# A change to a kernel

A Trainium2 kernel in Tile for eight cores. Each change is traced through the code before it is run; then its result is given, and at the end why.

## The inputs

From the reference program:

~~~python
D_MODEL = 1024
BATCH = 1
SEQ = 1024
DEPTH = 2
N_A_LAYERS = DEPTH // 2
N_B_LAYERS = DEPTH - N_A_LAYERS
CHUNK = 128
GMLP_WIDTH = 2 * D_MODEL
GMLP_GROUPS = 8
N_HEADS = 16
HEAD_DIM = D_MODEL // N_HEADS
D_FF = 4 * D_MODEL
Q_BLOCK = 128
MOD_INIT = 0.5
EPS = 1e-6
kernel_name = "yoco_gmlp_stickbreaking_hybrid"
_drawn_inputs = setup_float32
def setup_float32(seed: int = 0) -> dict:
    key = jax.random.key(0)
    ks = jax.random.split(key, 20)
    D = D_MODEL
    W = GMLP_WIDTH
    def nrm(k, shape, s):
        return jax.random.normal(k, shape, jnp.float32) * s
    return {
        "x": nrm(ks[0], (BATCH, SEQ, D), 1.0),
        "c": nrm(ks[1], (BATCH, D), 1.0),
        "mod_w": nrm(ks[2], (DEPTH, D, 6 * D), MOD_INIT * D ** -0.5),
        "mod_b": nrm(ks[3], (DEPTH, 6 * D), 0.02),
        "norm_g": 1.0 + nrm(ks[4], (DEPTH, 2, D), 0.02),
        "mlp_w_up": nrm(ks[5], (DEPTH, D, D_FF), D ** -0.5),
        "mlp_w_down": nrm(ks[6], (DEPTH, D_FF, D), D_FF ** -0.5),
        "a_w_in": nrm(ks[7], (N_A_LAYERS, D, 2 * W), D ** -0.5),
        "a_v_norm_g": 1.0 + nrm(ks[8], (N_A_LAYERS, W), 0.02),
        "a_w_spatial": nrm(ks[9], (N_A_LAYERS, GMLP_GROUPS, CHUNK, CHUNK), CHUNK ** -0.5),
        "a_b_spatial": 1.0 + nrm(ks[10], (N_A_LAYERS, GMLP_GROUPS, CHUNK), 0.02),
        "a_w_out": nrm(ks[11], (N_A_LAYERS, W, D), W ** -0.5),
        "kv_mod_w": nrm(ks[12], (D, 2 * D), MOD_INIT * D ** -0.5),
        "kv_mod_b": nrm(ks[13], (2 * D,), 0.02),
        "kv_norm_g": 1.0 + nrm(ks[14], (D,), 0.02),
        "kv_w": nrm(ks[15], (D, 2 * D), D ** -0.5),
        "k_norm_g": 1.0 + nrm(ks[16], (HEAD_DIM,), 0.02),
        "b_w_q": nrm(ks[17], (N_B_LAYERS, D, D), D ** -0.5),
        "q_norm_g": 1.0 + nrm(ks[18], (N_B_LAYERS, HEAD_DIM), 0.02),
        "b_w_out": nrm(ks[19], (N_B_LAYERS, D, D), D ** -0.5),
    }
def setup_float32(seed=0):
    import zlib
    import numpy as np
    out = dict(_drawn_inputs(seed))
    spreads = {}
    factors = {'norm_g': 2.775,
     'a_v_norm_g': 8.0,
     'a_b_spatial': 7.583,
     'kv_mod_b': 6.496,
     'kv_norm_g': 8.0,
     'k_norm_g': 8.0,
     'q_norm_g': 8.0}
    for name, (base, spread) in spreads.items():
        noise = np.random.default_rng([zlib.crc32(name.encode()), seed]).standard_normal(out[name].shape)
        drawn = base * np.exp(spread * noise) if base else spread * noise
        out[name] = __import__('jax').numpy.asarray(drawn.astype(out[name].dtype))
    for name, factor in factors.items():
        out[name] = (out[name] * factor).astype(out[name].dtype)
    return out
def setup_inputs():
    return {k: jnp.asarray(v).astype(jnp.bfloat16) for k, v in setup_float32(0).items()}
~~~

## The kernel

This version passes the check below.

~~~python
from contextlib import ExitStack
import concourse.bass as bass
from concourse import mybir
from concourse.masks import make_identity
ACT = mybir.ActivationFunctionType
ALU = mybir.AluOpType
ENG = mybir.EngineType
BF = mybir.dt.bfloat16
F16 = mybir.dt.float16
F32 = mybir.dt.float32
G = [list(range(8))]
EPS = 1e-6
ALL8 = ("core_a", "core_b", "hbm")
def input_shard_spec():
    return {
        "mlp_w_up": (None, None, ALL8),
        "mlp_w_down": (None, ALL8, None),
        "a_w_spatial": (None, ALL8, None, None),
        "a_b_spatial": (None, ALL8, None),
        "a_v_norm_g": (None, ALL8),
        "a_w_out": (None, ALL8, None),
        "b_w_q": (None, None, ALL8),
        "b_w_out": (None, ALL8, None),
    }
def kernel(tc, ins, outs):
    nc = tc.nc
    out = outs[0]
    pid = nc.sync.partition_id()
    with ExitStack() as es:
        const = es.enter_context(tc.sbuf_pool(name="const", bufs=1))
        wp = es.enter_context(tc.sbuf_pool(name="wp", bufs=1))
        act = es.enter_context(tc.sbuf_pool(name="act", bufs=2))
        mwp_stack = ExitStack()
        mwp = mwp_stack.enter_context(tc.sbuf_pool(name="mwp", bufs=1))
        pp = es.enter_context(tc.psum_pool(name="pp", bufs=4))
        pa = es.enter_context(tc.psum_pool(name="pa", bufs=2))
        def dep(inst, on, sync):
            kind = mybir.DependencyClass.Sync if sync else mybir.DependencyClass.NoSync
            tc.add_manual_dep(inst.ins, on.ins.name,
                              mybir.DependencyInfo(kind, mybir.DependencyReason.DATA), reason="order")
        def rows128(ap):
            return ap.rearrange("(k p) -> k p", p=128)
        def kp(ap):
            return ap.rearrange("(k p) c -> p k c", p=128)
        mw, modb = {}, {}
        def load_mod(i, src, bsrc, n, off, gate=None, pool=mwp, tag=None):
            mw[i] = pool.tile([128, 8, 128 * n], BF, name=f"mw{i}", tag=tag or f"mw{i}")
            modb[i] = const.tile([8, 128], BF, name=f"modb{i}")
            d = nc.sync.dma_start(out=mw[i][:], in_=kp(src)[:, :, bass.ds(pid * (128 * n) + off, 128 * n)])
            if gate is not None:
                dep(d, gate, True)
            nc.sync.dma_start(out=modb[i][0:n, :], in_=rows128(bsrc[bass.ds(pid * (128 * n) + off, 128 * n)]))
        cvec = const.tile([8, 128], BF, name="cvec")
        vec = const.tile([34, 128], BF, name="vec")
        vec2 = const.tile([32, 128], BF, name="vec2")
        xrow = act.tile([128, 4, 1024], BF, name="xrow", tag="hk", bufs=1)
        xr = const.tile([128, 1024], BF, name="xr")
        w_in = wp.tile([128, 8, 512], BF, name="w_in")
        w_in_d = kp(ins["a_w_in"][0, :, :])
        ws = const.tile([128, 128], BF, name="ws")
        bsp = const.tile([128, 128], BF, name="bsp")
        def load_x(eng, n):
            eng.dma_start(out=xrow[:, 2 * n:2 * n + 2, :],
                          in_=ins["x"][0, 256 * n:256 * n + 256, :].rearrange("(n p) d -> p n d", p=128))
        nc.scalar.dma_start(out=cvec[:], in_=rows128(ins["c"][0, :]))
        load_x(nc.scalar, 0)
        nc.scalar.dma_start(out=vec[32:34, :], in_=rows128(ins["a_v_norm_g"][0, :]))
        nc.scalar.dma_start(out=vec[0:32, :], in_=rows128(ins["norm_g"][:, :, :].flatten()))
        nc.vector.memset(vec2[:], 0.0)
        up, dn = {}, {}
        wqkv = wo = None
        for l in range(1):
            up[l] = wp.tile([128, 8, 512], BF, name=f"up{l}")
            dn[l] = wp.tile([128, 4, 1024], BF, name=f"dn{l}")
        w_out = wp.tile([128, 2, 1024], BF, name="w_out")
        def load_up(l, gate):
            if l == 1:
                up[l] = wp.tile([128, 8, 512], BF, name=f"up{l}")
            dep(nc.sync.dma_start(out=up[l][:], in_=kp(ins["mlp_w_up"][l, :, :])), gate, True)
        def load_dn(l, gate):
            if l == 1:
                dn[l] = wp.tile([128, 4, 1024], BF, name=f"dn{l}")
            dep(nc.sync.dma_start(out=dn[l][:], in_=kp(ins["mlp_w_down"][l, :, :])), gate, True)
        def load_qkv(gate):
            nonlocal wqkv, wo
            t = wp.tile([128, 4096], BF, name="wqkvo", tag="w_in")
            w = wqkv = t[:, 0:3072].rearrange("p (k c) -> p k c", k=8)
            wo = t[:, 3072:4096]
            dep(nc.sync.dma_start(out=w[:, :, 256:384], in_=kp(ins["b_w_q"][0, :, :])), gate, True)
            kvd = kp(ins["kv_w"][:, :])
            for s in range(2):
                nc.sync.dma_start(out=w[:, :, 128 * s:128 * s + 128],
                                  in_=kvd[:, :, bass.ds(pid * 128 + 1024 * s, 128)])
            nc.sync.dma_start(out=wo, in_=ins["b_w_out"][0, :, :])
        ident = const.tile([128, 128], BF, name="ident")
        make_identity(nc, ident[:])
        ident16 = const.tile([128, 128], F16, name="ident16")
        onesD = const.tile([128, 128], BF, name="onesD")
        nc.vector.memset(onesD[:], 1.0 / 1024)
        bones = const.tile([128, 128], BF, name="bones")
        nc.vector.memset(bones[:], 0.0)
        for e in range(2):
            nc.vector.memset(bones[64 * e:64 * e + 64, 64 * e:64 * e + 64], 1.0 / 64)
        def mask(name, dt, op, fill, base, cm):
            t = const.tile([128, 128], dt, name=name)
            nc.gpsimd.memset(t[:], 0.0 if fill else 1.0)
            nc.gpsimd.affine_select(out=t[:], in_=t[:], compare_op=op, fill=fill, base=base,
                                    pattern=[[-cm, 128]], channel_multiplier=cm)
            return t
        tri = mask("tri", BF, ALU.is_ge, 0.0, 0, 1)
        tric = mask("tric", BF, ALU.is_gt, 0.0, 0, -1)
        keepb = mask("keepb", BF, ALU.is_gt, 0.0, 0, -1)
        keep = mask("keep", F16, ALU.is_gt, 0.0, 0, -1)
        nc.gpsimd.tensor_copy(ident16[:], ident[:])
        epsb = const.tile([128, 1], F32, name="epsb")
        nc.vector.memset(epsb[:], EPS)
        mhalf = const.tile([128, 4], F32, name="mhalf")
        nc.gpsimd.memset(mhalf[:], -0.5)
        def ps_mm(dtype=F32, shape=(128, 512)):
            return pp.tile(list(shape), dtype, name="mm")
        def ps_az(dtype=F32, shape=(128, 512)):
            return pa.tile(list(shape), dtype, name="az", bufs=3)
        chain = [None]
        def exchange(dst, src, stream, **word):
            reducing = "reduce" in word
            with tc.collective(replica_groups=G, shared_outs=[dst], shared_ins=[src] if reducing else [],
                               sems=1, stream=stream) as cc:
                inc = cc.remote_dma_broadcast_einops(dst, src, remote_sem=cc.sems[0], **word)
                cc.wait_inc(cc.sems[0], inc, acquire=[dst], acquire_for_writing=[src] if reducing else [])
            if chain[0] is not None:
                dep(cc.last_trigger, chain[0], False)
            chain[0] = cc.last_trigger
            return cc.last_trigger
        def allgather(dst, src, stream):
            return exchange(dst, src, stream, repeat="R p f -> S p R f")
        def rscatter(dst, src, stream):
            return exchange(dst, src, stream, reduce="R p (S a) f -> S p (a f)", op=ALU.add, sizes={"S": 8})
        def alltoall(dst, src, stream):
            return exchange(dst, src, stream, rearrange="R p S f -> S p R f")
        gemv_last = [None, None]
        def gemv(*groups):
            tot = sum(n for _, n in groups)
            i0 = groups[0][0]
            ps = ps_az(F32, (128, 8))
            o = 0
            for i, n in groups:
                for b in range(n):
                    for k in range(8):
                        nc.tensor.matmul(ps[:, o + b:o + b + 1], mw[i][:, k, 128 * b:128 * b + 128], cT[:, k:k + 1],
                                         start=(k == 0), stop=False)
                    nc.tensor.matmul(ps[:, o + b:o + b + 1], modb[i][0:n, :], ident[0:n, b:b + 1],
                                     start=False, stop=True)
                o += n
            return gather_vectors(ps, groups, tot, i0)
        def gather_vectors(ps, groups, tot, i0):
            mine = const.tile([128, tot], F32, name=f"mm_{i0}")
            gemv_last[0] = nc.vector.tensor_copy(mine[:], ps[:, 0:tot])
            every = const.tile([128, 8, tot], F32, name=f"me_{i0}")
            gemv_last[1] = allgather(every[:], mine[:], "s")
            def vectors():
                res, o = [], 0
                for i, n in groups:
                    if len(groups) == 1:
                        flat = every[:].rearrange("p r b -> p (r b)")
                    else:
                        t = const.tile([128, 8, n], F32, name=f"mv_{i}")
                        nc.vector.tensor_copy(t[:], every[:, :, o:o + n])
                        flat = t[:].rearrange("p r b -> p (r b)")
                    res += [flat[:, 8 * v:8 * v + 8] for v in range(n)]
                    o += n
                return res
            return vectors
        c32 = const.tile([128, 8, 32], BF, name="c32")
        nc.vector.memset(c32[:], 0.0)
        sel = const.tile([128, 1], BF, name="sel")
        nc.vector.memset(sel[:], 0.0)
        for j in range(4):
            nc.vector.memset(sel[32 * j:32 * j + 1, :], 1.0)
        def gemv_rows(*groups):
            hls = []
            for i, n in groups:
                ps = ps_az()
                for kk in range(2):
                    for j in range(4):
                        nc.tensor.matmul(ps[32 * j:32 * j + 32, 0:128 * n], c32[:, 4 * kk + j, :], mw[i][:, 4 * kk + j, :],
                                         start=(kk == 0), stop=(kk == 1), skip_group_check=True)
                hl = act.tile([128, 2, 512], BF, name="mhl", tag="relu")
                nc.scalar.copy(hl[:, 0, 0:128 * n], ps[:, 0:128 * n])
                nc.vector.tensor_tensor(hl[:, 1, 0:128 * n], ps[:, 0:128 * n], hl[:, 0, 0:128 * n], ALU.subtract)
                hls.append(hl)
            def columns():
                tot = sum(n for _, n in groups)
                i0 = groups[0][0]
                ps = ps_az(F32, (128, 8))
                o = 0
                for (i, n), hl in zip(groups, hls):
                    for b in range(n):
                        for m in range(2):
                            nc.tensor.matmul(ps[:, o + b:o + b + 1], hl[:, m, 128 * b:128 * b + 128], sel[:],
                                             start=(m == 0), stop=False)
                        nc.tensor.matmul(ps[:, o + b:o + b + 1], modb[i][0:n, :], ident[0:n, b:b + 1],
                                         start=False, stop=True)
                    o += n
                return gather_vectors(ps, groups, tot, i0)
            return columns
        def scaled(dst_name, sc, g):
            a = const.tile([128, 8], F32, name=dst_name)
            nc.vector.scalar_tensor_tensor(a[:], sc, 1.0, g, ALU.add, ALU.mult)
            return a[:]
        xT = []
        pending = {0: [], 1: []}
        def absorb(h, count=8):
            todo, pending[h] = pending[h][:count], pending[h][count:]
            for kind, t, k0, nk in todo:
                x = xT[h][:, k0:k0 + nk, :].rearrange("p k f -> p (k f)")
                if kind == "fold":
                    nc.vector.tensor_tensor(x, x, t, ALU.add)
                else:
                    ps = ps_mm()
                    for r in range(8):
                        nc.tensor.matmul(ps[:, 0:64 * nk], ident[:], t[:, r, :], start=(r == 0), stop=(r == 7))
                    nc.vector.tensor_tensor(x, x, ps[:, 0:64 * nk], ALU.add)
        def rsqrt_act(dst, src, scale):
            nc.scalar.activation(dst, src, ACT.Ln, scale=scale, bias=epsb[:])
            nc.scalar.activation(dst, dst, ACT.Exp, scale=-0.5)
        def lnexp():
            nc.scalar.preload_act_table_set("natural_log_exp_and_others")
        nst = {}
        def norm_a(h, a=None):
            absorb(h)
            sq = act.tile([128, 8, 64], BF, name="nsq", bufs=1)
            nc.scalar.activation(sq[:], xT[h][:], ACT.Square)
            xa = None
            if a is not None:
                xa = act.tile([128, 8, 64], F32, name="nxa", bufs=1)
                nc.vector.tensor_tensor(xa[:], xT[h][:], a.unsqueeze(2).to_broadcast([128, 8, 64]), ALU.mult)
            nst[h] = sq, xa
        def norm_b(h, s=None, split=False):
            sq, xa = nst[h]
            ps = ps_mm(F32, (128, 64))
            for k in range(8):
                nc.tensor.matmul(ps[:], onesD[:], sq[:, k, :], start=(k == 0), stop=(k == 7))
            rstd = act.tile([128, 64], F32, name="nrstd")
            rsqrt_act(rstd[:], ps[:], 1.0)
            own = act.tile([128, 8, 64], BF, name="nown")
            every = act.tile([128, 8, 512], BF, name="nall")
            step = 4 if split else 8
            rb = rstd[:].unsqueeze(1).to_broadcast([128, step, 64])
            for k in range(0, 8, step):
                ks = slice(k, k + step)
                if s is None:
                    nc.vector.tensor_tensor(own[:, ks, :], xT[h][:, ks, :], rb, ALU.mult)
                else:
                    nc.vector.tensor_tensor(xa[:, ks, :], xa[:, ks, :], rb, ALU.mult)
                    nc.vector.tensor_tensor(own[:, ks, :], xa[:, ks, :],
                                            s[:, ks].unsqueeze(2).to_broadcast([128, step, 64]), ALU.add)
                trig = allgather(every[:, :, 64 * k:64 * k + 64 * step], own[:, ks, :].rearrange("p k f -> p (k f)"),
                                 "CDEF"[2 * h + k // 4] if split else "AB"[h])
            return every, trig
        cnt = [0]
        def evict_scaled(dst, ps, g, on_act=True):
            cnt[0] += 1
            if on_act:
                return nc.scalar.activation(dst, ps, ACT.Copy, scale=g)
            return nc.vector.tensor_scalar(dst, ps, g, None, ALU.mult)
        def rf(t):
            return t.rearrange("p (r f) -> p r f", r=8)
        def project(h, lhs, rhss, gate, pieces=(8,), a2a=False, hooks={}, streams=None,
                    on_act=True, split_last=False):
            n = len(rhss)
            last, k0, p = None, 0, 0
            if not isinstance(a2a, tuple):
                a2a = (a2a,) * len(pieces)
            part = act.tile([128, 4096], BF, name="part")
            if any(a2a):
                recv = act.tile([128, 4096], BF, name="recv", tag="hT", bufs=1)
            def piece(t, k0, nk):
                return t[:, 512 * k0:512 * (k0 + nk)].rearrange("p (s f) -> p s f", s=8)
            lead = {1: 1, 2: 3, 4: 2}[n]
            tiles8 = {}
            def matmuls(k, i0, i1):
                if split_last and k == 7:
                    tiles8[k] = ps_mm(F32, (128, 256)), ps_mm(F32, (128, 256))
                    for c in range(2):
                        for i in range(n):
                            nc.tensor.matmul(tiles8[k][c][:], lhs(i, k), rhss[i][:, 256 * c:256 * c + 256],
                                             start=(i == 0), stop=(i == n - 1))
                    return
                if i0 == 0:
                    tiles8[k] = ps_mm()
                for i in range(i0, i1):
                    nc.tensor.matmul(tiles8[k][:], lhs(i, k), rhss[i], start=(i == 0), stop=(i == n - 1))
            for k in range(8):
                if lead == 1:
                    matmuls(k, 0, n)
                elif k < lead:
                    for kk in range(lead if k == 0 else 0):
                        matmuls(kk, 0, n - 1)
                    matmuls(k, n - 1, n)
                else:
                    matmuls(k, 0, n)
                ps = tiles8.pop(k)
                nk, kk = pieces[p], k - k0
                src = piece(part, k0, nk)
                dst, g = src[:, :, 64 * kk:64 * kk + 64], gate[:, k:k + 1]
                if split_last and k == 7:
                    quarters = [q[:].rearrange("p (r f) -> p r f", r=4) for q in ps]
                    nc.vector.tensor_scalar(dst[:, 0:4, :], quarters[0], g, None, ALU.mult)
                    nc.scalar.activation(dst[:, 4:8, :], quarters[1], ACT.Copy, scale=g)
                else:
                    evict_scaled(dst, rf(ps[:]), g, k in on_act if isinstance(on_act, tuple) else on_act and cnt[0] % 2 == 0)
                if kk == nk - 1:
                    stream = streams[p] if streams else "AB"[h]
                    if a2a[p]:
                        red = piece(recv, k0, nk)
                        last = alltoall(red, src, stream)
                    else:
                        red = act.tile([128, 64 * nk], BF, name=f"red{nk}")[:]
                        last = rscatter(red, src, stream)
                    pending[h].append(("a2a" if a2a[p] else "fold", red, k0, nk))
                    k0, p = k + 1, p + 1
                if k in hooks:
                    hooks[k]()
            return last
        def mlp(h, l, every, gate, hooks={}, **kw):
            hid = act.tile([128, 4, 512], BF, name="hid")
            for i in range(4):
                ps = ps_mm()
                for k in range(8):
                    nc.tensor.matmul(rf(ps[:]), up[l][:, k, 128 * i:128 * i + 128],
                                     every[:, :, 64 * k:64 * k + 64], start=(k == 0), stop=(k == 7))
                    if ("up", i, k) in hooks:
                        hooks["up", i, k]()
                r = act.tile([128, 512], F32, name="relu")
                nc.scalar.activation(r[:], ps[:], ACT.Relu)
                nc.vector.tensor_tensor(hid[:, i, :], r[:], r[:], ALU.mult)
                if ("up", i) in hooks:
                    hooks["up", i]()
            return project(h, lambda i, k: dn[l][:, i, 128 * k:128 * k + 128], [hid[:, i, :] for i in range(4)],
                           gate, hooks=hooks, **kw)
        gs = {}
        def gmlp_v(h, hT, hooks={}, ks=range(8)):
            vg = mwp.tile([128, 4, 256], BF, name="vg", bufs=2)
            vss = mwp.tile([128, 4], F32, name="vss", bufs=2)
            for n2 in range(2):
                ps = ps_mm()
                for n in (2 * n2, 2 * n2 + 1):
                    o = ps[:, 256 * (n % 2):256 * (n % 2) + 256]
                    for k in ks:
                        nc.tensor.matmul(o, hT[:, k, 128 * n:128 * n + 128], w_in[:, k, 256:512],
                                         start=(k == ks[0]), stop=(k == ks[-1]))
                    if n in hooks:
                        hooks[n]()
                nc.scalar.activation(vg[:, 2 * n2:2 * n2 + 2, :].rearrange("p a b -> p (a b)"), ps[:], ACT.Gelu)
                for n in (2 * n2, 2 * n2 + 1):
                    sq = mwp.tile([128, 256], BF, name="vsq", bufs=2)
                    if n % 2:
                        nc.scalar.activation(sq[:], vg[:, n, :], ACT.Square, accum_out=vss[:, n:n + 1])
                    else:
                        nc.vector.scalar_tensor_tensor(sq[:], vg[:, n, :], 1.0, vg[:, n, :], ALU.mult, ALU.mult,
                                                       accum_out=vss[:, n:n + 1])
            vse = mwp.tile([128, 8, 4], F32, name="vse", bufs=2)
            trig = allgather(vse[:], vss[:], "s")
            gs[h] = dict(vg=vg, vse=vse, hT=hT, u=mwp.tile([128, 2, 512], BF, name="u", bufs=2),
                         uz=mwp.tile([128, 2, 512], BF, name="uz", bufs=2))
            return trig
        def gmlp_u(h, i, hook=None):
            g = gs[h]
            ps = ps_mm()
            for k in range(8):
                nc.tensor.matmul(ps[:], w_in[:, k, 128 * i:128 * i + 128], g["hT"][:, k, :],
                                 start=(k == 0), stop=(k == 7))
                if k == 3 and hook:
                    hook()
            nc.scalar.activation(g["u"][:, i, :], ps[:], ACT.Gelu)
        def gmlp_s(h):
            g = gs[h]
            vr = mwp.tile([128, 4], F32, name="vr", bufs=2)
            nc.vector.tensor_reduce(vr[:], g["vse"][:].rearrange("p r n -> p n r"), mybir.AxisListType.X, ALU.add)
            nc.gpsimd.tensor_scalar(vr[:], vr[:], 2048 * EPS, None, ALU.add)
            nc.gpsimd.tensor_tensor(vr[:], vr[:], mhalf[:], ALU.pow)
            g["vr"] = vr
            g["wsn"] = mwp.tile([128, 4, 128], BF, name="wsn", bufs=2)
        def gmlp_w(h):
            g = gs[h]
            wsn, vr = g["wsn"], g["vr"]
            for n in range(4):
                nc.vector.tensor_scalar(wsn[:, n, :], wsT[:], vr[:, n:n + 1], 2048 ** 0.5, ALU.mult, ALU.mult)
        def gmlp_z(h, i):
            g = gs[h]
            wsn = g["wsn"]
            if True:
                ps = ps_az()
                for n in range(4):
                    nc.tensor.matmul(ps[:, 128 * n:128 * n + 128], g["vg"][:, n, 128 * i:128 * i + 128],
                                     wsn[:, n, :], start=True, stop=True)
                z = mwp.tile([128, 4, 128], BF, name="zg", bufs=2)
                nc.vector.scalar_tensor_tensor(z[:], ps[:].rearrange("p (n t) -> p n t", n=4),
                                               vecs[:, 32 + i:33 + i],
                                               bsp[:].unsqueeze(1).to_broadcast([128, 4, 128]),
                                               ALU.mult, ALU.add)
                nc.vector.tensor_tensor(g["uz"][:, i, :], z[:].rearrange("p n t -> p (n t)"), g["u"][:, i, :], ALU.mult)
        def gmlp_out(h, **kw):
            uz = gs[h]["uz"]
            return project(h, lambda i, k: w_out[:, i, 128 * k:128 * k + 128], [uz[:, i, :] for i in range(2)],
                           g1_0, **kw)
        qT = const.tile([128, 1024], BF, name="qT")
        kT = const.tile([128, 1024], BF, name="kT")
        vT = const.tile([128, 1032], F32, name="vT")
        dv = const.tile([128, 8, 128], F16, name="dv")
        rk = const.tile([128, 8, 2], F32, name="rk")
        nc.gpsimd.memset(vT[:, 0:8], 0.0)
        gqk = sh1_1 = sc1_1 = g1_1 = sh2_1 = sc2_1 = g2_1 = kv_sh = kv_sc = a1_1 = a2_1 = akv = None
        bqkv = const.tile([128, 3], F32, name="bqkv")
        hl = const.tile([128, 2, 8, 2], BF, name="hl")
        def fold_bias():
            for i, s in enumerate((kv_sh, sh1_1)):
                nc.vector.tensor_copy(hl[:, i, :, 0], s)
                nc.vector.tensor_tensor(hl[:, i, :, 1], s, hl[:, i, :, 0], ALU.subtract)
        def fold_modulation(k):
            if k == 3:
                shift_biases()
            scale_weights(2 * k - 6, 2 * k - 4)
        def shift_biases():
            ps = ps_mm(F32, (128, 3, 2))
            for i in range(3):
                for k in range(8):
                    nc.tensor.matmul(ps[:, i, :], wqkv[:, k, 128 * i:128 * i + 128], hl[:, i // 2, k, :],
                                     start=(k == 0), stop=(k == 7))
            nc.vector.tensor_reduce(bqkv[:], ps[:], mybir.AxisListType.X, ALU.add)
        def scale_weights(k0, k1):
            for k in range(k0, k1):
                nc.scalar.activation(wqkv[:, k, 256:384], wqkv[:, k, 256:384], ACT.Copy, scale=a1_1[:, k:k + 1])
                nc.vector.tensor_scalar(wqkv[:, k, 0:256], wqkv[:, k, 0:256], akv[:, k:k + 1], None, ALU.mult)
        def qkv_proj(i, ps, e, k0, k1):
            for k in range(k0, k1):
                nc.tensor.matmul(rf(ps[:]), wqkv[:, k, 128 * i:128 * i + 128], e[:, :, 64 * k:64 * k + 64],
                                 start=(k == 0), stop=(k == 7))
        def square(ps, i):
            sq = act.tile([128, 512], BF, name="qsq")
            nc.scalar.activation(sq[:], ps[:], ACT.Square, bias=bqkv[:, i:i + 1])
            return sq
        def qk(h, e, mid=None):
            pq = ps_mm()
            for k in range(0, 8, 2):
                qkv_proj(2, pq, e, k, k + 2)
                yield 1
            sq = square(pq, 2)
            ps = ps_mm()
            qkv_proj(0, ps, e, 0, 3)
            yield 1
            ss = ps_az()
            nc.tensor.matmul(ss[:], bones[:], sq[:], start=True, stop=True)
            rs = act.tile([128, 512], F32, name="qrs", bufs=1)
            nc.scalar.activation(rs[:], ss[:], ACT.Ln, bias=epsb[:])
            nc.scalar.activation(rs[:], rs[:], ACT.Exp, scale=-0.5)
            qkv_proj(0, ps, e, 3, 5)
            yield 1
            qkv_proj(0, ps, e, 5, 8)
            yield 1
            sqk = square(ps, 0)
            if mid:
                mid()
            nc.vector.scalar_tensor_tensor(qT[:, 512 * h:512 * h + 512], pq[:], bqkv[:, 2:3], rs[:], ALU.add, ALU.mult)
            nc.vector.tensor_scalar(kT[:, 512 * h:512 * h + 512], ps[:], bqkv[:, 0:1], gqk[:], ALU.add, ALU.mult)
            yield 1
            ks = ps_az(F32, (128, 8))
            for n in range(4):
                nc.tensor.matmul(ks[:, 2 * n:2 * n + 2], sqk[:, 128 * n:128 * n + 128], bones[:, 0:128:64],
                                 start=True, stop=True)
            rsqrt_act(rk[:, 4 * h:4 * h + 4, :].rearrange("p a b -> p (a b)"), ks[:], 1.0)
        def v(h, e):
            pv = ps_mm()
            for k in range(0, 8, 2):
                qkv_proj(1, pv, e, k, k + 2)
                yield 1
            o = 8 + 512 * h
            nc.vector.tensor_scalar(vT[:, o:o + 512], pv[:], bqkv[:, 1:2], None, ALU.add)
            d = act.tile([128, 512], F16, name="dvT", bufs=1)
            nc.vector.tensor_tensor(d[:], vT[:, o - 1:o + 511], vT[:, o:o + 512], ALU.subtract)
            yield 1
            pt = ps_mm(F16, (128, 4, 128))
            for n in range(4):
                nc.tensor.transpose(pt[:, n, :], d[:, 128 * n:128 * n + 128], ident16[:])
            nc.vector.tensor_copy(dv[:, 4 * h:4 * h + 4, :], pt[:])
        sps = {}
        def tiles(h):
            nj = 4 * h + 4
            return [(e, j, max(0, (j - 4 * h) * 128), j >= 4 * h) for j in range(nj - 1, -1, -1) for e in range(2)]
        def softplus(h):
            for e in range(2):
                sps[e] = mwp.tile([128, 8, 512], BF, name=f"sp{e}", tag=("mw1", "sp1")[e])
            for e, j, c0, diag in tiles(h):
                z = ps_az()
                nc.tensor.matmul(z[:, c0:512], kT[64 * e:64 * e + 64, 128 * j:128 * j + 128],
                                 qT[64 * e:64 * e + 64, 512 * h + c0:512 * h + 512], start=True, stop=True)
                nc.scalar.activation(sps[e][:, j, c0:512], z[:, c0:512], ACT.Softplus, scale=rk[:, j, e:e + 1])
                if diag:
                    d = sps[e][:, j, c0:c0 + 128]
                    nc.vector.tensor_tensor(d, d, keepb[:], ALU.mult)
                yield 1
        def sticks(h):
            nj = 4 * h + 4
            order = tiles(h)
            po = pa.tile([128, 512], F32, name="ao", bufs=1)
            acc = [ps_az() for e in range(2)]
            wts = {}
            def av(e, j, c0, diag):
                nc.tensor.matmul(po[64 * e:64 * e + 64, c0:512], dv[:, j, 64 * e:64 * e + 64],
                                 wts.pop((e, j))[:, c0:512],
                                 start=(j == nj - 1), stop=(j == 0), skip_group_check=True)
            for n, (e, j, c0, diag) in enumerate(order):
                if n >= 2:
                    cp = order[n - 2][2]
                    nc.tensor.matmul(acc[e][:, cp:512], tric[:], sps[e][:, j + 1, cp:512], start=False, stop=False,
                                     skip_group_check=True)
                nc.tensor.matmul(acc[e][:, c0:512], tri[:], sps[e][:, j, c0:512], start=(j == nj - 1), stop=(j == 0),
                                 skip_group_check=True)
                wt = act.tile([128, 512], F16, name="wt", bufs=4)
                nc.scalar.activation(wt[:, c0:512], acc[e][:, c0:512], ACT.Exp, scale=-1.0)
                if diag:
                    nc.vector.tensor_tensor(wt[:, c0:c0 + 128], wt[:, c0:c0 + 128], keep[:], ALU.mult)
                wts[e, j] = wt
                if n >= 3 and e == 1:
                    av(*order[n - 3])
                    av(*order[n - 2])
                yield 1
            av(*order[-2])
            av(*order[-1])
            oT = act.tile([128, 512], BF, name="oT")
            nc.vector.tensor_tensor(oT[:], po[:], vT[:, 512 * h + 7:512 * h + 519], ALU.add)
            hold["oT", h] = oT
        def attn_out(h, **kw):
            oT = hold["oT", h]
            return project(h, lambda i, k: wo[:, 128 * k:128 * k + 128], [oT[:]], g1_1, **kw)
        def run(g, n=1000):
            for _ in range(n):
                if next(g, 0) == 0:
                    return
        def final_a(h, k0, nk):
            absorb(h, 1)
            xb = act.tile([128, 8, 64], BF, name="xb")[:, 0:nk, :]
            nc.vector.tensor_copy(xb, xT[h][:, k0:k0 + nk, :])
            for k in range(k0, k0 + nk, 4):
                hold["xb", h, k] = xb[:, k - k0:k - k0 + 4, :]
        def final_b(h, streams, pools):
            pss = []
            for k0 in (0, 4):
                xb = hold["xb", h, k0]
                ps = ps_az(BF, (64, 512))
                for k in range(4):
                    nc.tensor.transpose(ps[:, 128 * k:128 * k + 128], xb[:, k, :], ident[:])
                pss.append(ps)
            for i, (ps, stream, (pool, tag)) in enumerate(zip(pss, streams, pools)):
                rows = act.tile([64, 512], BF, name="rows")
                if i == 0:
                    nc.scalar.copy(rows[:], ps[:])
                else:
                    nc.vector.tensor_copy(rows[:], ps[:])
                fin = pool.tile([64, 8, 512], BF, name="fin", tag=tag, bufs=1)
                allgather(fin[:], rows[:], stream)
                nc.sync.dma_start(
                    out=out[0, 512 * h:512 * h + 512, 512 * i:512 * i + 512].rearrange("(r f) d -> f r d", f=64),
                    in_=fin[:])
        def split_residual(h):
            hi = act.tile([128, 8, 64], BF, name="xhi", tag="nsq", bufs=1)
            nc.vector.tensor_copy(hi[:], xT[h][:])
            lo = act.tile([128, 8, 64], BF, name="xlo", tag="xb")
            nc.vector.tensor_tensor(lo[:], xT[h][:], hi[:], ALU.subtract)
            hold["hl", h] = hi, lo
            hold["fin", h] = act.tile([64, 4, 8, 256], BF, name="fin1", tag="hk", bufs=1)
        def final_piece(h, p, stream):
            kind, t, k0, nk = pending[h].pop(0)
            hi, lo = hold["hl", h]
            ps = [ps_az(F32, (128, 128)) for c in range(nk)]
            parts = [t] if kind == "fold" else [t[:, r, :] for r in range(8)]
            n = len(parts) + 2
            for i in range(n):
                for c in range(nk):
                    lhs = (hi, lo)[i][:, k0 + c, :] if i < 2 else parts[i - 2][:, 64 * c:64 * c + 64]
                    nc.tensor.matmul(ps[c][64 * c:64 * c + 64, :], lhs, ident[:], start=(i == 0), stop=(i == n - 1),
                                     skip_group_check=True)
            rows = act.tile([64, 128 * nk], BF, name=f"rows{nk}", bufs=4)
            nc.vector.tensor_copy(rows[:, 0:128], ps[0][0:64, :])
            if nk == 2:
                nc.scalar.copy(rows[:, 128:256], ps[1][64:128, :])
            fin = hold["fin", h][:, k0 // 2, :, 128 * (k0 % 2):128 * (k0 % 2) + 128 * nk]
            allgather(fin, rows[:], stream)
            if nk == 2 or k0 % 2:
                k0 -= k0 % 2
                nc.sync.dma_start(
                    out=out[0, 512 * h:512 * h + 512, 128 * k0:128 * k0 + 256].rearrange("(r f) d -> f r d", f=64),
                    in_=hold["fin", h][:, k0 // 2, :, :])
        with tc.manual_schedule(engines={ENG.PE, ENG.Activation, ENG.DVE, ENG.SP}):
            hold = {}
            lnexp()
            load_mod(0, ins["mod_w"][0, :, :], ins["mod_b"][0, :], 2, 0)
            load_x(nc.sync, 1)
            nc.sync.dma_start(out=w_in[:, :, 256:512], in_=w_in_d[:, :, bass.ds(pid * 256 + 2048, 256)])
            warm = pa.tile([128, 512], F32, name="ao", bufs=1)
            ones = const.tile([128, 512], BF, name="ones")
            nc.vector.memset(ones[:], 1.0)
            def warm_up(n):
                for _ in range(n):
                    nc.tensor.matmul(warm[:], onesD[:], ones[:], start=True, stop=True)
            warm_up(4)
            cps = ps_az(BF, (128, 64))
            nc.tensor.transpose(cps[:, 0:8], cvec[:], ident[0:8, 0:8])
            cT = const.tile([128, 8], BF, name="cT")
            nc.vector.tensor_copy(cT[:], cps[:, 0:8])
            nc.vector.tensor_copy(c32[:, :, 0], cT[:])
            xss = const.tile([128, 4], F32, name="xss")
            xrs = const.tile([128, 4], F32, name="xrs")
            xps = [[ps_mm(BF, (128, 4, 256)) for _ in range(2)] for m in range(2)]
            def row_square(m):
                for n in (2 * m, 2 * m + 1):
                    sq = mwp.tile([128, 1024], BF, name="xsq", tag="zg", bufs=2)
                    if n % 2 == 0:
                        nc.scalar.activation(sq[:], xrow[:, n, :], ACT.Square, accum_out=xss[:, n:n + 1])
                    else:
                        nc.vector.scalar_tensor_tensor(sq[:], xrow[:, n, :], 1.0, xrow[:, n, :], ALU.mult, ALU.mult,
                                                       accum_out=xss[:, n:n + 1])
                rsqrt_act(xrs[:, 2 * m:2 * m + 2], xss[:, 2 * m:2 * m + 2], 1.0 / 1024)
            def row_scale(m):
                for n in (2 * m, 2 * m + 1):
                    nc.vector.tensor_scalar(xrow[:, n, :], xrow[:, n, :], xrs[:, n:n + 1], None, ALU.mult)
            def row_transpose(m):
                for n in (2 * m, 2 * m + 1):
                    for k in range(8):
                        nc.tensor.transpose(xps[m][k // 4][:, k % 4, 128 * (n % 2):128 * (n % 2) + 128],
                                            xrow[:, n, 128 * k:128 * k + 128], ident[:])
            def row_modulate(m, k, on_act):
                src, dst = xps[m][k // 4][:, k % 4, :], hT0[:, k, 256 * m:256 * m + 256]
                if on_act:
                    nc.scalar.activation(dst, src, ACT.Identity, bias=sh1_0[:, k:k + 1], scale=a1_0[:, k:k + 1])
                else:
                    nc.vector.tensor_scalar(dst, src, a1_0[:, k:k + 1], sh1_0[:, k:k + 1], ALU.mult, ALU.add)
            warm_up(7)
            row_square(0)
            row_scale(0)
            mod0 = gemv((0, 2))
            gate = gemv_last[0]
            for h in (1, 0):
                d = nc.sync.dma_start(out=xr[64 * h:64 * h + 64, :],
                                      in_=ins["x"][0, bass.ds(pid * 64 + 512 * h, 64), :])
                if h == 1:
                    dep(d, gate, True)
            nc.sync.dma_start(out=w_in[:, :, 0:256], in_=w_in_d[:, :, bass.ds(pid * 256, 256)])
            nc.sync.dma_start(out=ws[:], in_=ins["a_w_spatial"][0, 0, :, :])
            nc.sync.dma_start(out=bsp[:], in_=ins["a_b_spatial"][0, 0, :].partition_broadcast(128))
            load_mod(1, ins["mod_w"][0, :, :], ins["mod_b"][0, :], 4, 2048)
            nc.sync.dma_start(out=w_out[:], in_=kp(ins["a_w_out"][0, :, :]))
            nc.sync.dma_start(out=vec2[0:8, :], in_=rows128(ins["kv_norm_g"][:]))
            for e in range(2):
                nc.sync.dma_start(out=vec2[10:11, 64 * e:64 * e + 64], in_=ins["k_norm_g"][:].unsqueeze(0))
                nc.sync.dma_start(out=vec2[11:12, 64 * e:64 * e + 64], in_=ins["q_norm_g"][:, :])
            vps = ps_az(BF, (128, 34))
            nc.tensor.transpose(vps[:], vec[:], ident[0:34, 0:34])
            vecs = const.tile([128, 34], F32, name="vecs")
            nc.vector.tensor_copy(vecs[:], vps[:])
            def ng(l, i):
                o = (2 * l + i) * 8
                return vecs[:, o:o + 8]
            row_transpose(0)
            warm_up(5)
            row_square(1)
            sh1_0, sc1_0 = mod0()
            a1_0 = scaled("a1_0", sc1_0, ng(0, 0))
            hT0 = act.tile([128, 8, 512], BF, name="hT", bufs=1)
            for k in (0, 1, 4, 5, 6, 7):
                row_modulate(0, k, k > 3)
            row_scale(1)
            for k in (2, 3):
                row_modulate(0, k, False)
            for h in range(2):
                t = const.tile([128, 8, 64], F32, name=f"xT{h}")
                xT.append(t)
            rps = ps_az(BF, (128, 8, 128))
            def second_rows():
                for k in range(8):
                    nc.tensor.transpose(rps[:, k, :], xr[:, 128 * k:128 * k + 128], ident[:])
                nc.scalar.copy(xT[1][:], rps[:, :, 64:128])
                norm_a(1, a1_0)
                row_transpose(1)
                for k in range(8):
                    row_modulate(1, k, k > 3)
            def first_exchange():
                hold["x1"], t = norm_b(1, sh1_0)
                nc.vector.tensor_copy(xT[0][:], rps[:, :, 0:64])
            vt0 = gmlp_v(0, hT0, {0: second_rows, 1: first_exchange}, (0, 1, 4, 5, 6, 7, 2, 3))
            wps = ps_az(BF, (128, 128))
            nc.tensor.transpose(wps[:], ws[:], ident[:])
            wsT = const.tile([128, 128], BF, name="wsT")
            nc.vector.tensor_copy(wsT[:], wps[:])
            nc.gpsimd.affine_select(out=wsT[:], in_=wsT[:], compare_op=ALU.is_ge, fill=0.0, base=0,
                                    pattern=[[1, 128]], channel_multiplier=-1)
            mod1 = gemv_rows((1, 4))
            gmlp_u(0, 0)
            def finish1():
                hold["mod1"] = mod1()
                load_up(0, gemv_last[1])
            gmlp_u(0, 1, finish1)
            x1 = hold["x1"]
            hT1 = act.tile([128, 8, 512], BF, name="hk", bufs=1)
            for k in range(8):
                nc.vector.tensor_copy(rf(hT1[:, k, :]), x1[:, :, 64 * k:64 * k + 64])
            gmlp_s(0)
            gmlp_w(0)
            vt1 = gmlp_v(1, hT1, {2: lambda: gmlp_z(0, 0), 3: lambda: gmlp_z(0, 1)})
            load_dn(0, vt1)
            g1_0, sh2_0, sc2_0, g2_0 = hold["mod1"]()
            a2_0 = scaled("a2_0", sc2_0, ng(0, 1))
            p0 = gmlp_out(0, pieces=(4, 2, 2), a2a=True, streams="AGH", hooks={4: lambda: gmlp_s(1)})
            load_mod(2, ins["mod_w"][1, :, :], ins["mod_b"][1, :], 3, 0, gate=p0, pool=wp, tag="up1")
            load_mod(4, ins["mod_w"][1, :, :], ins["mod_b"][1, :], 3, 3072, pool=wp, tag="dn1")
            gmlp_w(1)
            gmlp_u(1, 0)
            gmlp_z(1, 0)
            absorb(0, 1)
            gmlp_u(1, 1)
            absorb(0, 1)
            gmlp_z(1, 1)
            lnexp()
            norm_a(0, a2_0)
            def m0():
                hold["m0"], t = norm_b(0, sh2_0, split=True)
            t = gmlp_out(1, hooks={0: m0}, on_act=(0, 2, 3, 5, 6))
            def start2():
                hold["mod2"] = gemv_rows((2, 3), (4, 3))
            def finish2():
                hold["mod2"] = hold["mod2"]()
            def start3():
                hold["mod3"] = gemv_rows((3, 2))
            def finish3():
                hold["mod3"] = hold["mod3"]()
            load_mod(3, ins["kv_mod_w"][:, :], ins["kv_mod_b"][:], 2, 0, gate=t, tag="mw0")
            load_qkv(t)
            def n1():
                hold["m1"], t = norm_b(1, sh2_0)
                load_up(1, t)
            p0 = mlp(0, 0, hold["m0"], g2_0, hooks={("up", 0): start2, ("up", 1, 6): finish2, ("up", 3): lambda: norm_a(1, a2_0), 1: n1, 4: start3, 6: finish3})
            load_dn(1, p0)
            def q0():
                hold["q0"], t = norm_b(0)
            def vectors1():
                nonlocal gqk, sh1_1, sc1_1, g1_1, sh2_1, sc2_1, g2_1, kv_sh, kv_sc, a1_1, a2_1, akv
                sh1_1, sc1_1, g1_1, sh2_1, sc2_1, g2_1 = hold["mod2"]()
                kv_sh, kv_sc = hold["mod3"]()
                a1_1 = scaled("a1_1", sc1_1, ng(1, 0))
                a2_1 = scaled("a2_1", sc2_1, ng(1, 1))
                vps2 = ps_az(BF, (128, 32))
                nc.tensor.transpose(vps2[:], vec2[:], ident[0:32, 0:32])
                vecs2 = const.tile([128, 32], F32, name="vecs2")
                nc.vector.tensor_copy(vecs2[:], vps2[:])
                gqk = const.tile([128, 1], F32, name="gqk")
                nc.vector.scalar_tensor_tensor(gqk[:], vecs2[:, 10:11], 0.125, vecs2[:, 11:12], ALU.mult, ALU.mult)
                akv = scaled("akv", kv_sc, vecs2[:, 0:8])
                fold_bias()
            mlp(1, 0, hold["m1"], g2_0, hooks={("up", 3): lambda: norm_a(0), 1: q0, 2: vectors1,
                       **{k: (lambda k=k: fold_modulation(k)) for k in (3, 4, 5, 6)}},
                     pieces=(4, 2, 2), a2a=(False, True, True), streams="BIJ", split_last=True)
            def resid1():
                norm_a(1)
            g = qk(0, hold["q0"], resid1)
            run(g, 2)
            absorb(1, 1)
            run(g, 4)
            absorb(1, 1)
            run(g)
            vg0 = v(0, hold["q0"])
            run(vg0, 2)
            hold["q1"], _ = norm_b(1, split=True)
            nc.scalar.preload_act_table_set("softplus")
            sg = softplus(0)
            run(sg, 2)
            run(vg0, 3)
            run(sg)
            lnexp()
            st, g, vg1 = sticks(0), qk(1, hold["q1"]), v(1, hold["q1"])
            run(g, 2)
            run(vg0)
            run(st, 2)
            for _ in range(5):
                run(st, 1)
                run(g, 1)
            run(st, 1)
            run(vg1, 2)
            run(st)
            run(g)
            nc.scalar.preload_act_table_set("softplus")
            sg = softplus(1)
            run(vg1, 2)
            run(sg, 2)
            def fill(k):
                run(sg, 1 if k < 3 else 2)
            attn_out(0, pieces=(4, 4), a2a=(False, True), streams="GH", on_act=False, hooks={k: (lambda k=k: fill(k)) for k in range(8)})
            run(vg1, 1)
            run(sg)
            lnexp()
            sg = sticks(1)
            run(sg, 2)
            run(vg1)
            run(sg, 1)
            norm_a(0, a2_1)
            run(sg, 2)
            hold["m0"], t = norm_b(0, sh2_1)
            run(sg)
            def m1n():
                hold["m1"], t = norm_b(1, sh2_1)
            mlp(0, 1, hold["m0"], g2_1, hooks={("up", 0, 4): lambda: attn_out(1), 1: lambda: norm_a(1, a2_1), 2: m1n})
            def last(p):
                return lambda: final_piece(1, p, "WXYZ"[p])
            mlp(1, 1, hold["m1"], g2_1,
                hooks={("up", 0): lambda: split_residual(1), ("up", 2): lambda: final_a(0, 0, 8),
                       ("up", 3): lambda: final_b(0, "ST", ((wp, "up0"), (wp, "dn0"))),
                       5: last(0), 7: last(1)},
                pieces=(2, 2, 2, 2), a2a=True, streams="UVPQ", split_last=True)
            last(2)()
            last(3)()
        mwp_stack.close()
~~~

## The check

Each version is built for the chip and then run in the instruction-level simulator with its race detector on. The run must end, and the outputs must be finite and agree with the reference within bounds. A version can fail by a data race, a semaphore race, a deadlock, NaN or inf, wrong values, a read of memory that it has not written, or a refusal by the build. The simulator fills memory that was never written with NaN and refuses most reads of bytes that still belong to an earlier tile. Tile gives a tile its slot at its first write; tiles of one tag take their slots in the order in which the code first writes them, while other ready work may be reordered; a deadlock over slots is found when the kernel is built. The race detector takes semaphore waits and drains, with what follows from them, as order. Queue order serves between TensorE's matmuls and transposes, except in the row-tile case below; on another engine it does not order a compute instruction's write after an earlier compute instruction's read, whatever the distance. It also counts as data races, when nothing orders them, two engines on one PSUM bank and 32-partition quadrant, reads included; two matmuls from different row tiles of one tiling mode into one bank and quadrant; and two Pool instructions in which different Q7 cores both read or both write the same 16 partitions, the cores being counted from each operand's start partition. A wait on an engine's compute instruction covers its earlier compute instructions. Most reads of SBUF or PSUM bytes last written under another tensor's name are refused, padding included.

## Change 1, to the kernel above

~~~diff
--- before.py
+++ after.py
@@ -597,10 +597,10 @@
             load_mod(0, ins["mod_w"][0, :, :], ins["mod_b"][0, :], 2, 0)
             load_x(nc.sync, 1)
             nc.sync.dma_start(out=w_in[:, :, 256:512], in_=w_in_d[:, :, bass.ds(pid * 256 + 2048, 256)])
-            warm = pa.tile([128, 512], F32, name="ao", bufs=1)
             ones = const.tile([128, 512], BF, name="ones")
             nc.vector.memset(ones[:], 1.0)
             def warm_up(n):
+                warm = pa.tile([128, 512], F32, name="ao", bufs=1)
                 for _ in range(n):
                     nc.tensor.matmul(warm[:], onesD[:], ones[:], start=True, stop=True)
             warm_up(4)
@@ -791,12 +791,14 @@
             sg = softplus(1)
             run(vg1, 2)
             run(sg, 2)
+            warm_up(3)
             def fill(k):
                 run(sg, 1 if k < 3 else 2)
             attn_out(0, pieces=(4, 4), a2a=(False, True), streams="GH", on_act=False, hooks={k: (lambda k=k: fill(k)) for k in range(8)})
             run(vg1, 1)
             run(sg)
             lnexp()
+            warm_up(4)
             sg = sticks(1)
             run(sg, 2)
             run(vg1)
~~~

### Trace

1. Hunk 1 moves `warm = pa.tile([128, 512], F32, name="ao", bufs=1)` into `warm_up`, so each call makes its own tile under tag `ao`, a one-bank slot of pool `pa`. Hunk 2 adds `warm_up(3)` after `run(sg, 2)` and before `attn_out(0, ...)`, and `warm_up(4)` after `lnexp()` and before `sg = sticks(1)`. Both add TensorE matmuls from `onesD` and `ones` into the `ao` bank.

2. Names and operands. `warm` appears nowhere outside `warm_up`, and `pa`, `onesD` and `ones` are in its scope. `ones` is a `const` tile, written whole by `nc.vector.memset(ones[:], 1.0)` before the first call; `onesD` is also whole from its memset. `const` stays open to the end and no other tile carries either tag, so the late reads find both values under their own names. Each matmul is bf16 128x128 by 128x512 into fp32, exactly one 2 KiB bank, which the Trainium skill's PSUM page allows.

3. Bank count: `pp` takes four `mm` banks; `pa` takes three `az` and one `ao`. That is 8 of 8 before and after, because the new tiles share the `ao` tag with bufs=1.

4. The `ao` tiles in order of first write: W1 (4 matmuls), W2 (7), W3 (5), then `po` of sticks(0), W4 (3), W5 (4), `po` of sticks(1). With one slot, does any later tile need the slot while an earlier one still has accesses to be issued? W1, W2 and W3 finish inside their calls and nothing reads them, so each release depends on its TensorE writes alone. W1 to W2 is a TensorE write after a TensorE write from the same row tile, which queue order serves.

5. `po` of sticks(0): `po = pa.tile(...)` runs at the first `run(st, 2)`, and the first `av` comes at n=3. `run(st)` drains the generator before `softplus(1)`, so the last two `av` calls and `nc.vector.tensor_tensor(oT[:], po[:], ...)` are all emitted before `warm_up(3)`. W4 therefore waits on a DVE instruction that already stands earlier in the DVE order. That instruction needs `av` matmuls earlier on TensorE and `vT` from earlier work. No edge points back to W4, so no cycle forms.

6. Could W4 overwrite the bank during the DVE read, a bank conflict? The release of `po` depends on all its accessors, the `oT` read included, so W4's first matmul is ordered after that DVE instruction. The second and third follow it on the same queue. The suspicion closes on the slot release.

7. W5 after W4: again TensorE after TensorE. `po` of sticks(1) is created at `run(sg, 2)` following `sg = sticks(1)`, which stands after `warm_up(4)`. Its first write, at n=3, falls in the `run(sg, 1)` after `run(vg1)`. W5 has no reader on another engine, so nothing else can collide in that bank.

8. Accumulation bits. W5 leaves 1.0 in every element and all written bits set. For h=1, nj=8: the first `av` per e has j=7, c0=384, start=True. It clears the whole bank over quadrants 0-1 for e=0 and 2-3 for e=1, then writes columns 384:512. At j=6, c0=256, columns 256:384 find clear bits and are overwritten, while 384:512 add. At j=4, c0=0 brings in the last columns, 0:128. Middle trip j=3 and last trip j=0 cover 0:512 and add. No 1.0 survives, and every byte read by `oT` was written under `po`.

9. Row tiles: warm matmuls use K=128, and `av` uses `dv[:, j, 64*e:64*e+64]`, also K=128. No pair of different row tiles meets in the bank.

10. Neighbours of the new matmuls. Before W4 on TensorE are two softplus score matmuls into `az`; after it come the `attn_out(0)` matmuls into `mm`. W4 touches neither tag. W5 sits between the last softplus work and the first `tri` matmul into `acc`. `warm_up` allocates no `az`, so the three-slot rotation is unchanged. The activation table order set by `lnexp()` is untouched, as only TensorE gains instructions. Collective waits and semaphores of `exchange` are likewise unchanged.

11. Weighing: no data path consumes a warm tile. The riskiest new access is W4's first write to the bank holding sticks(0)'s `po`. It is closed by the `oT` tensor_tensor being emitted when `run(st)` drains, together with the slot release that waits for it. Next is stale 1.0 under sticks(1), closed by `start=(j == nj - 1)`. The forecast is that the version passes, the added matmuls serving only to keep TensorE busy.

Verdict before the run: it passes the check (chance of passing: 95 in 100).

### Result

The version passed the check.

## Why change 1 passed

A near version deadlocked:

~~~text
concourse.bass_interp.DeadlockException: Deadlock detected!
Tile ao_1334 (needed by I-1357, InstMatmult from kernel.py::509) is waiting for a slot of tag 'ao' (without tag= or offset=, a tile's tag is its name) of pool 'pa' (bufs=1); all of that tag's slots are held by ao_184.
If the tiles on a line above must be live at the same time, raise bufs= for their tag or give some of them another tag.
Core 0, ins I-1358, InstMatmult from kernel.py::509 deadlocked waiting for instruction I-1357, InstMatmult from kernel.py::509 to start in instruction I-1358
[cut]
~~~

From that version to this one:

~~~diff
--- before.py
+++ after.py
@@ -598,8 +598,8 @@
             load_x(nc.sync, 1)
             nc.sync.dma_start(out=w_in[:, :, 256:512], in_=w_in_d[:, :, bass.ds(pid * 256 + 2048, 256)])
-            warm = pa.tile([128, 512], F32, name="ao", bufs=1)
             ones = const.tile([128, 512], BF, name="ones")
             nc.vector.memset(ones[:], 1.0)
             def warm_up(n):
+                warm = pa.tile([128, 512], F32, name="ao", bufs=1)
                 for _ in range(n):
                     nc.tensor.matmul(warm[:], onesD[:], ones[:], start=True, stop=True)
~~~

The riskiest place is the single `ao` slot of pool `pa`, shared by the warm-up tiles and by `po` in `sticks`. The line that keeps it right is `warm = pa.tile([128, 512], F32, name="ao", bufs=1)` inside `warm_up`. Each call gets its own tile, whose last access is the call's last matmul, so it can be released before the next `po` is written. In TensorE order the tiles go: three early warm-ups, `po` of `sticks(0)`, `warm_up(3)`, `warm_up(4)`, `po` of `sticks(1)`. No tile is accessed after its successor's first write.

The near version kept one `warm` for all calls. Its later accesses in `warm_up(3)` and `warm_up(4)` stand after the `av` matmuls of `sticks(0)`, and TensorE is under `tc.manual_schedule`. The message fits: `ao_1334`, needed by matmul I-1357, waits for a slot "held by ao_184". By the diff's line numbers, line 509 is the matmul in `av`, so `ao_1334` is a `po`: that of `sticks(0)`, the first to need the slot. Its holder `ao_184` is the shared `warm`, the only `ao` tile written before it. The release needed matmuls queued behind the one that waited for it.

The deciding rule is that one slot passes on only after every access of its holder: Tile's release of a tile depends on all its accessors, and the message shows a first write waiting for that release. Values stay sound because nothing reads the warm tiles and `start=(j == nj - 1)` restarts `po`.

On a chip. No chip run of this version is shown, and a pass in the simulator leaves that open.

The trace in hindsight. Steps 4 and 5 decided it: they ask whether a later `ao` tile needs the slot while an earlier one still has accesses to issue, and order the calls.

Step 7 is false in "falls in the `run(sg, 1)` after `run(vg1)`": `run(sg, 2)` covers n=0 and 1, that `run(sg, 1)` covers n=2, and n=3 falls in the `run(sg, 2)` after `norm_a(0, a2_1)`.

Step 8 is false in "leaves 1.0 in every element": `onesD` holds 1/1024 and 128 rows are summed, giving 0.125. "No 1.0 survives" there and "stale 1.0" in step 11 carry the same wrong value, though what they conclude, that no warm value reaches `po`, is true. Neither slip changes the argument.

The pass settles the doubts over the slot cycle and the bank conflict for the simulator; no step rested on left-out lines.

To carry over. When new uses of a tile under a bufs=1 tag are added later in a manually scheduled kernel, list every tile of that tag in order and check that none is accessed after the next one's first write; a fresh tile per call keeps those lifetimes apart here.
